# A change to a kernel

A Trainium2 kernel in Tile. Each change is traced through the code before it is run; then its result is given, and at the end why.

## The inputs

From the reference program:

~~~python
D_MODEL = 1024
BATCH = 1
SEQ = 512
DEPTH = 2
N_EVEN = (DEPTH + 1) // 2
N_ODD = DEPTH // 2
HG_HEADS = 4
HG_DK = 128
HG_DV = 128
HG_WIDTH = HG_HEADS * HG_DK
HG_CHUNK = 32
CV_CH = D_MODEL - HG_HEADS * HG_DV
CV_K = 31
IN_COLS = 4 * HG_WIDTH + 2 * CV_CH
POOL_WINDOWS = (2, 4, 8, 16)
POOL_GROUPS = len(POOL_WINDOWS)
POOL_CH = D_MODEL // POOL_GROUPS
MEM_LEN = 256
XA_HEADS = 4
XA_DH = D_MODEL // XA_HEADS
D_FF = -(-(8 * D_MODEL) // (3 * 256)) * 256
ALPHA = (2 * DEPTH) ** 0.25
BETA = (8 * DEPTH) ** -0.25
LN_EPS = 1e-5
RMS_EPS = 1e-6
N_A_LAYERS = DEPTH // 2
N_B_LAYERS = DEPTH - N_A_LAYERS
GLA_HEADS = 4
GLA_KEY_DIM = D_MODEL // 2
GLA_VAL_DIM = D_MODEL
GLA_HK = GLA_KEY_DIM // GLA_HEADS
GLA_HV = GLA_VAL_DIM // GLA_HEADS
GLA_GATE_RANK = 16
GLA_GATE_NORM = 16.0
GLA_CHUNK = 64
A_PROJ = 2 * GLA_KEY_DIM + 2 * GLA_VAL_DIM + GLA_GATE_RANK
SWA_HEAD_DIM = 64
SWA_Q_HEADS = D_MODEL // SWA_HEAD_DIM
SWA_GROUP = 8
SWA_KV_HEADS = SWA_Q_HEADS // SWA_GROUP
def setup_inputs(seed=0):
    out = dict(first_inputs(seed))
    for name, value in second_inputs(seed + 1).items():
        if name != "x":
            out[name + "_2"] = value
    return out
def setup_inputs(seed=0):
    import zlib
    import numpy as np
    out = dict(_drawn_inputs(seed))
    spreads = {}
    factors = {'lb_param': 4.502,
     'mem_ln_g': 8.0,
     'mem_ln_b': 3.469,
     'hg_norm_g': 8.0,
     'cv_b': 5.804,
     'cv_ln_g': 8.0,
     'cv_ln_b': 8.0,
     'pool_scale': 6.3,
     'a_onorm_2': 4.872,
     'kv_norm_2': 8.0,
     'b_sinks_2': 35.172,
     'ln_mlp_2': 3.784,
     'ln_final_2': 7.449}
    for name, (base, spread) in spreads.items():
        noise = np.random.default_rng([zlib.crc32(name.encode()), seed]).standard_normal(out[name].shape)
        drawn = base * np.exp(spread * noise) if base else spread * noise
        out[name] = __import__('jax').numpy.asarray(drawn.astype(out[name].dtype))
    for name, factor in factors.items():
        out[name] = (out[name] * factor).astype(out[name].dtype)
    return out
~~~

## The kernel

This version passes the check below.

~~~python
from contextlib import ExitStack, contextmanager
import numpy as np
import concourse.bass as bass
import concourse.bacc as bacc
import concourse.tile as tile
from concourse import mybir
from concourse.bass_utils import run_bass_kernel_spmd
F32 = mybir.dt.float32
F32R = mybir.dt.float32r
I32 = mybir.dt.int32
AF = mybir.ActivationFunctionType
ALU = mybir.AluOpType
AX = mybir.AxisListType
ALPHA = 4.0 ** 0.25
LN_EPS = 1e-5
RMS_EPS = 1e-6
HG_SCALE_KEYS = 128
D_FF = 2816
IDENT = 0
TRI = 128
REV = 256
POOLR = 384
NCONST = 448
TRI_B = 448
REV_B = 576
NSHAPE = 704
EACH = ((0,), (1,), (2,), (3,))
HALVES = ((0, 1), (2, 3))
BIAS_W = 384
def shape_constants():
    c = np.zeros((128, NSHAPE), np.float32)
    i = np.arange(128)
    c[:, IDENT:IDENT + 128] = np.eye(128)
    for size, tri, rev in ((32, TRI, REV), (64, TRI_B, REV_B)):
        same = (i[:, None] // size) == (i[None, :] // size)
        c[:, tri:tri + 128] = same & (i[:, None] <= i[None, :])
        c[:, rev:rev + 128] = same & (i[:, None] > i[None, :])
    for g, w in enumerate((2, 4, 8, 16)):
        c[:, POOLR + 16 * g:POOLR + 16 * g + 16] = 1.0 / np.minimum(np.arange(1, 17), w)
    return c
def bucket_onehot():
    m = np.arange(BIAS_W)
    dist = 255 - m
    n = np.maximum(dist, 0)
    large = 16 + (np.log(np.maximum(n, 1) / 16) / np.log(128 / 16) * 16).astype(np.int32)
    bucket = np.where(n < 16, n, np.minimum(large, 31)).astype(np.int32)
    valid = (dist >= 0) & (dist < 128)
    c = np.zeros((33, BIAS_W), np.float32)
    c[bucket[valid], m[valid]] = 1.0
    c[32, ~valid] = 1.0
    return c
class Net:
    def __init__(self, tc, a, ctx):
        self.tc, self.nc, self.a = tc, tc.nc, a
        pool = lambda name, bufs, **kw: ctx.enter_context(tc.tile_pool(name=name, bufs=bufs, **kw))
        self.const = pool("const", 1)
        self.wp = pool("wp", 4)
        self.rawp = pool("rawp", 3)
        self.big = pool("big", 16)
        self.work = pool("work", 2)
        self.small = pool("small", 4)
        self.mm = pool("mm", 5, space=bass.MemoryType.PSUM)
        self.aux = pool("aux", 3, space=bass.MemoryType.PSUM)
        self.n = 0
        nc = self.nc
        self.consts = self.const.tile([128, NCONST], F32, name="consts")
        nc.sync.dma_start(self.consts, a["consts"][:, :NCONST])
        self.ident = self.consts[:, IDENT:IDENT + 128]
        self.gains_T = self.const.tile([128, 40], F32, name="gains_T")
        self.half = self.const.tile([128, 8], F32, name="half")
        nc.gpsimd.memset(self.half, -0.5)
        self.r = []
        for t in range(4):
            self.r.append(self.const.tile([128, 1024], F32, name=f"r{t}"))
            nc.sync.dma_start(self.r[t], a["x"][0, t * 128:(t + 1) * 128, :])
            if t == 1:
                self.first = self.chunk(a["ab_w_in"][0], 2560)
    @contextmanager
    def later(self, by):
        p = self.tc.cur_priority
        self.tc.cur_priority = p + by
        yield
        self.tc.cur_priority = p
    def nm(self, s):
        self.n += 1
        return f"{s}_{self.n}"
    def slot(self, shape, dt=F32, name="s"):
        return self.big.tile(shape, dt, tag="big", name=self.nm(name))
    def wt(self, shape, tag, dt=F32, bufs=2):
        return self.work.tile(shape, dt, tag=tag, name=self.nm(tag), bufs=bufs)
    def st(self, shape, tag):
        if len(shape) == 3:
            return self.small.tile(shape, F32, tag="bn", name=self.nm(tag), bufs=4)
        t = self.small.tile([128, 8], F32, tag="st", name=self.nm(tag), bufs=16)
        return t[:, :shape[1]]
    def bank(self, shape):
        return self.mm.tile(shape, F32, tag="mm", name=self.nm("mm"))
    def xbank(self, shape):
        return self.aux.tile(shape, F32, tag="aux", name=self.nm("aux"))
    def bload(self, dst, ap):
        self.nc.sync.dma_start(dst, ap.unsqueeze(0).broadcast_to(list(dst.shape)))
    def bcast(self, ap, tag, width):
        t = self.work.tile([128, width], F32, tag=tag, name=self.nm(tag), bufs=2)
        self.bload(t, ap)
        return t
    def bslot(self, ap):
        t = self.slot([128, 1024], name="gain")
        self.bload(t, ap)
        return t
    def tmp(self):
        return self.wt([128, 512], "tmp", bufs=3)
    def split(self, hi, lo, src):
        self.nc.scalar.activation(hi, src, AF.Copy)
        self.nc.vector.tensor_tensor(lo, src, hi.bitcast(F32), ALU.subtract)
    def chunk(self, W, c0, w=512, k0=0, nk=8, ahead=150, gain=None):
        nc = self.nc
        units = []
        with self.tc.high_priority(offset=ahead):
            for k in range(k0, k0 + nk, 2):
                raw = self.rawp.tile([128, 2, w], F32, tag="raw", name=self.nm("raw"))
                nc.sync.dma_start(
                    raw, W[k * 128:(k + 2) * 128, c0:c0 + w].rearrange("(k p) c -> p k c", p=128))
                u = self.wp.tile([128, 2, 2, w], F32R, tag="w", name=self.nm("w"))
                if gain is None:
                    self.split(u[:, 0], u[:, 1], raw)
                else:
                    for i in range(2):
                        g = gain[:, k + i:k + i + 1]
                        nc.scalar.activation(u[:, 0, i], raw[:, i], AF.Identity, scale=g)
                        nc.vector.scalar_tensor_tensor(u[:, 1, i], raw[:, i], g, u[:, 0, i].bitcast(F32),
                                                       ALU.mult, ALU.subtract)
                units.append(u)
        return units
    def mm3(self, ps, lh, ll, rh, rl, start, stop):
        nc = self.nc
        nc.tensor.matmul(ps, lh, rh, start=start, stop=False)
        nc.tensor.matmul(ps, lh, rl, start=False, stop=False)
        nc.tensor.matmul(ps, ll, rh, start=False, stop=stop)
    def lin_a(self, xT, W, c0, evac, w=512, halves=False, width=512, **kw):
        units = kw.pop("units", None) or self.chunk(W, c0, w, **kw)
        nf = w // 128
        spans = [(0, width // 2), (width // 2, width)] if halves else [(0, width)]
        for t0, t1 in spans:
            ps = [self.bank([128, t1 - t0]) for _ in range(nf)]
            for k in range(8):
                u = units[k // 2]
                xh, xl = xT(k)
                for f in range(nf):
                    sl = slice(f * 128, f * 128 + 128)
                    self.mm3(ps[f], u[:, 0, k % 2, sl], u[:, 1, k % 2, sl],
                             xh[:, t0:t1], xl[:, t0:t1], k == 0, k == 7)
            for f in range(nf):
                evac(f, ps[f], t0, t1)
    def mm_b(self, ps, tiles, xT, units, ks, nk):
        for k in ks:
            u = units[k // 2]
            xh, xl = xT(k)
            for i, t in enumerate(tiles):
                tk = slice(t * 128, t * 128 + 128)
                self.mm3(ps[i], xh[:, tk], xl[:, tk], u[:, 0, k % 2], u[:, 1, k % 2], k == 0, k == nk - 1)
    def lin_b(self, xT, W, c0, evac, w=512, k0=0, nk=8, groups=((0, 1, 2, 3),), **kw):
        units = self.chunk(W, c0, w, k0, nk, **kw)
        for tiles in groups:
            ps = [self.bank([128, w]) for _ in tiles]
            self.mm_b(ps, tiles, xT, units, range(nk), nk)
            for i, t in enumerate(tiles):
                evac(t, ps[i])
    def pair_view(self, hi, lo):
        return lambda k: (hi[k // 4][:, k % 4, :], lo[k // 4][:, k % 4, :])
    def new_xT(self, name="xT", n=2):
        hi = [self.slot([128, 4, 512], F32R, name + "h") for _ in range(n)]
        lo = [self.slot([128, 4, 512], F32R, name + "l") for _ in range(n)]
        return hi, lo
    def transpose4(self, src):
        ps = self.xbank([128, 4, 128])
        for j in range(4):
            self.nc.tensor.transpose(ps[:, j, :], src[:, j * 128:j * 128 + 128], self.ident)
        return ps
    def to_T(self, src, hi, lo, t, half):
        ps = self.transpose4(src)
        tk = slice(t * 128, t * 128 + 128)
        self.split(hi[half][:, :, tk], lo[half][:, :, tk], ps)
    def rstd(self, var, out, eps, scale=None):
        nc = self.nc
        n = out.shape[-1]
        if scale is None:
            nc.gpsimd.tensor_scalar(out, var, eps, None, ALU.add)
        else:
            nc.gpsimd.tensor_scalar(out, var, scale, eps, ALU.mult, ALU.add)
        nc.gpsimd.tensor_tensor(out, out, self.half[:, :n], ALU.pow)
    def ln_stats(self, parts, eps=LN_EPS):
        nc = self.nc
        st = self.st([128, len(parts), 6], "bn")
        for i, p in enumerate(parts):
            nc.vector.bn_stats(st[:, i, :], p)
        mv = self.st([128, 2], "mv")
        nc.vector.bn_aggr(mv, st)
        rs = self.st([128, 1], "rs")
        self.rstd(mv[:, 1:2], rs, eps)
        return mv, rs
    def ln_tile(self, x, g, b, dst=None):
        nc = self.nc
        dst = x if dst is None else dst
        mv, rs = self.ln_stats([x[:, :512], x[:, 512:]])
        nc.vector.scalar_tensor_tensor(dst, x, mv[:, 0:1], g, ALU.subtract, ALU.mult)
        nc.vector.scalar_tensor_tensor(dst, dst, rs[:, 0:1], b, ALU.mult, ALU.add)
    def resid(self, t, ps, c0, first=False):
        r = self.r[t][:, c0:c0 + 512]
        if first:
            self.nc.vector.scalar_tensor_tensor(r, r, ALPHA, ps, ALU.mult, ALU.add)
        else:
            self.nc.vector.tensor_tensor(r, r, ps, ALU.add)
    def hgrn_mixer(self):
        nc, a = self.nc, self.a
        W = a["ab_w_in"][0]
        hi, lo = self.new_xT()
        for t in range(4):
            for half in range(2):
                self.to_T(self.r[t][:, half * 512:half * 512 + 512], hi, lo, t, half)
        xT = self.pair_view(hi, lo)
        pack1 = self.slot([128, 4, 512], name="pack1")
        pack2 = self.slot([128, 4, 512], name="pack2")
        lb, om, hg, cg = (pack1[:, i, :] for i in range(4))
        cb = pack2[:, 2, :]
        cw, cwT = pack2[:, 3, 0:128], pack2[:, 3, 128:256]
        nc.gpsimd.dma_start(cw[0:124, :], a["cv_w"][0, :, 0, :].rearrange("j (c p) -> (j c) p", p=128))
        nc.gpsimd.dma_start(cw[124:128, :], a["cv_b"][0].rearrange("(c p) -> c p", p=128))
        cps = self.xbank([128, 128])
        nc.tensor.transpose(cps, cw, self.ident)
        nc.scalar.activation(cwT, cps, AF.Copy)
        u = self.slot([128, 4, 512], name="u")
        acc = self.slot([128, 4, 512], name="acc")
        def ev_gate(f, ps, t0, t1):
            nc.scalar.activation(u[:, f, t0:t1], ps, AF.Sigmoid)
        def ev_a(f, ps, t0, t1):
            nc.vector.tensor_tensor(u[:, f, t0:t1], u[:, f, t0:t1], ps, ALU.mult)
        self.lin_a(xT, W, 2560, ev_gate, halves=True, units=self.first)
        self.lin_a(xT, W, 2048, ev_a)
        mT = self.mem_T(0)
        lbr = self.slot([128, 3, 512], name="lbr")
        nc.gpsimd.dma_start(lbr, a["lb_param"].unsqueeze(0).broadcast_to([128, 3, 512]))
        nc.vector.tensor_tensor(om, lbr[:, 0], lbr[:, 1], ALU.max)
        nc.vector.tensor_tensor(om, om, lbr[:, 2], ALU.max)
        for i in range(3):
            nc.vector.tensor_tensor(lbr[:, i], lbr[:, i], om, ALU.subtract)
        nc.scalar.activation(lbr, lbr, AF.Exp)
        nc.vector.tensor_tensor(om, lbr[:, 0], lbr[:, 1], ALU.add)
        nc.vector.tensor_tensor(om, om, lbr[:, 2], ALU.add)
        nc.vector.reciprocal(om, om)
        nc.vector.tensor_tensor(lb, lbr[:, 0], om, ALU.mult)
        nc.vector.tensor_scalar(om, lb, -1.0, 1.0, ALU.mult, ALU.add)
        lf = self.slot([128, 4, 512], name="lf")
        kt = self.slot([128, 4, 512], name="kt")
        ke = self.slot([128, 4, 512], name="ke")
        def ev_f(t, ps):
            nc.scalar.activation(lf[:, t], ps, AF.Sigmoid)
            nc.scalar.activation(kt[:, t], ps, AF.Sigmoid, scale=-1.0)
            nc.vector.tensor_tensor(lf[:, t], lf[:, t], om, ALU.mult)
            nc.vector.tensor_tensor(lf[:, t], lf[:, t], lb, ALU.add)
            nc.vector.tensor_tensor(kt[:, t], kt[:, t], om, ALU.mult)
        self.lin_b(xT, W, 512, ev_f)
        v = self.slot([128, 4, 512], name="v")
        self.lin_b(xT, W, 1024, lambda t, ps: nc.scalar.activation(v[:, t], ps, AF.Copy))
        nc.scalar.activation(lf, lf, AF.Ln)
        with self.later(3000):
            self.conv(u, acc, cwT)
        qt = self.slot([128, 4, 512], name="qt")
        dec = pack2[:, 3, 256:320].rearrange("p (t h c) -> p t h c", t=4, h=4)
        for t in range(4):
            self.cums(t, lf[:, t], kt[:, t], ke[:, t], qt[:, t], dec[:, t], TRI, REV, 32)
        self.lin_b(xT, W, 0, lambda t, ps: nc.vector.tensor_tensor(qt[:, t], qt[:, t], ps, ALU.mult))
        self.kv_k(0, mT)
        self.kv_v(0, mT)
        g = self.slot([128, 4, 512], name="g")
        self.bload(hg, a["hg_norm_g"][0])
        def ev_g(t, ps):
            nc.scalar.activation(g[:, t], ps, AF.Silu)
            nc.gpsimd.tensor_tensor(g[:, t], g[:, t], hg, ALU.mult)
        self.masked = [pack2[:, i, :].rearrange("p (h t) -> p h t", h=4) for i in range(2)]
        nc.gpsimd.memset(pack2[:, 0:2, :], 0.0)
        col = lambda x: lambda t, h: x[:, t, h * 128:h * 128 + 128]
        self.recur(qt, kt, ke, col(v), dec, TRI, 32, 128, col(qt))
        self.lin_b(xT, W, 1536, ev_g)
        yh, yl = self.new_xT("yT")
        for t in range(4):
            nc.gpsimd.tensor_tensor(qt[:, t], qt[:, t], g[:, t], ALU.mult)
            self.to_T(qt[:, t, :], yh, yl, t, 0)
        self.bload(cg, a["cv_ln_g"][0])
        self.bload(cb, a["cv_ln_b"][0])
        for t in range(4):
            ps = self.xbank([128, 4, 128])
            for f in range(4):
                nc.tensor.transpose(ps[:, f, :], acc[:, f, t * 128:t * 128 + 128], self.ident)
            pf = ps.rearrange("p a b -> p (a b)")
            mv, rs = self.ln_stats([pf])
            cu = self.tmp()
            nc.vector.scalar_tensor_tensor(cu, pf, mv[:, 0:1], cg, ALU.subtract, ALU.mult)
            nc.vector.scalar_tensor_tensor(cu, cu, rs[:, 0:1], cb, ALU.mult, ALU.add)
            nc.scalar.activation(cu, cu, AF.Silu)
            self.to_T(cu, yh, yl, t, 1)
        lg, lb_ = self.gains("ln_mix", 0)
        yT = self.pair_view(yh, yl)
        Wo = a["ab_w_out"][0]
        self.lin_b(yT, Wo, 0, lambda t, ps: self.resid(t, ps, 0, True))
        self.lin_b(yT, Wo, 512, self.tail(512, True, (lg, lb_), self.next_split()), groups=EACH)
    def gains(self, name, l):
        return self.bcast(self.a[name + "_g"][l], "w4k", 1024), self.bcast(self.a[name + "_b"][l], "w4k", 1024)
    def tail(self, c0, first, norm, nxt):
        def ev(t, ps):
            self.resid(t, ps, c0, first)
            if norm is not None:
                self.ln_tile(self.r[t], *norm)
            nxt(t)
        return ev
    def next_split(self):
        hi, lo = self.hi, self.lo = self.new_xT()
        def nxt(t):
            for half in range(2):
                self.to_T(self.r[t][:, half * 512:half * 512 + 512], hi, lo, t, half)
        return nxt
    def next_raw(self):
        self.xraw = [self.slot([128, 4, 512], name="xraw") for _ in range(2)]
        def nxt(t):
            for half in range(2):
                ps = self.transpose4(self.r[t][:, half * 512:half * 512 + 512])
                self.nc.scalar.activation(self.xraw[half][:, :, t * 128:t * 128 + 128], ps, AF.Copy)
        return nxt
    def rms_scale(self, t):
        ss = self.st([128, 1], "ss1")
        sq = self.zbuf()
        self.nc.scalar.activation(sq, self.r[t], AF.Square, accum_out=ss)
        rs = self.st([128, 1], "rs")
        self.rstd(ss, rs, RMS_EPS, 1.0 / 1024)
        return rs, sq
    def zbuf(self):
        return self.slot([128, 1024], name="z")
    def load_gains(self):
        nc, a = self.nc, self.a
        rows = self.tmp()[:40, :128]
        for i, g in enumerate((a["ln_mix_2"][0], a["ln_mix_2"][1], a["ln_mlp_2"][0], a["ln_mlp_2"][1], a["kv_norm_2"])):
            nc.gpsimd.dma_start(rows[8 * i:8 * i + 8, :], g.rearrange("(k p) -> k p", p=128))
        ps = self.xbank([128, 40])
        nc.tensor.transpose(ps, rows, self.ident[:40, :40])
        nc.scalar.activation(self.gains_T, ps, AF.Copy)
    def gain(self, i):
        return self.gains_T[:, 8 * i:8 * i + 8]
    def next_unit(self):
        hi, lo = self.hi, self.lo = self.new_xT()
        def nxt(t):
            rs, z = self.rms_scale(t)
            self.nc.scalar.activation(z, self.r[t], AF.Identity, scale=rs)
            for half in range(2):
                self.to_T(z[:, half * 512:half * 512 + 512], hi, lo, t, half)
        return nxt
    def next_out(self, g, out):
        def nxt(t):
            rs, z = self.rms_scale(t)
            self.nc.vector.scalar_tensor_tensor(z, self.r[t], rs, g, ALU.mult, ALU.mult)
            self.nc.sync.dma_start(out[0, t * 128:(t + 1) * 128, :], z)
        return nxt
    def conv(self, u, acc, cwT):
        nc = self.nc
        for lag in range(31):
            for f in range(4):
                col = cwT[:, 4 * (30 - lag) + f:4 * (30 - lag) + f + 1]
                bias = cwT[:, 124 + f:125 + f]
                src, dst = u[:, f, :512 - lag], acc[:, f, lag:]
                if lag == 0:
                    (nc.gpsimd if f == 3 else nc.vector).tensor_scalar(dst, src, col, bias, ALU.mult, ALU.add)
                elif f == 3:
                    p = self.wt([128, 512], "conv", bufs=1)[:, lag:]
                    nc.scalar.activation(p, src, AF.Identity, scale=col)
                    nc.gpsimd.tensor_tensor(dst, dst, p, ALU.add)
                else:
                    nc.vector.scalar_tensor_tensor(dst, src, col, dst, ALU.mult, ALU.add)
    def cums(self, t, lf, kt, ke, qt, dec, tri, rev, size, scale=1.0):
        nc = self.nc
        pb = self.xbank([128, 512])
        nc.tensor.matmul(pb, self.consts[:, tri:tri + 128], lf, start=True, stop=True)
        pr = self.xbank([128, 512])
        nc.tensor.matmul(pr, self.consts[:, rev:rev + 128], lf, start=True, stop=True)
        nc.scalar.activation(qt, pb, AF.Exp, scale=scale)
        nc.scalar.activation(ke, pr, AF.Exp, scale=scale)
        nc.vector.tensor_tensor(ke, ke, kt, ALU.mult)
        nc.scalar.activation(lf, pb, AF.Exp, scale=-scale)
        nc.vector.tensor_tensor(kt, kt, lf, ALU.mult)
        pd = self.transpose4(qt)
        nc.vector.tensor_copy(dec, pd[:, :, size - 1::size])
    def recur(self, qt, kt, ke, vh, dec, tri, size, dv, out):
        states = {}
        def intra(t):
            states[t] = self.advance(t, qt, kt, ke, vh, dec, states.get(t - 1), tri, size, dv)
            return states[t]
        self.staged(range(4), intra, lambda t, got: self.readout(t, got, states.get(t - 1), vh, size, dv, out))
    def advance(self, t, qt, kt, ke, vh, dec, before, tri, size, dv):
        nc = self.nc
        nch = 128 // size
        ps = self.transpose4(qt[:, t, :])
        qT = self.tmp().rearrange("p (h t) -> p h t", h=4)
        nc.scalar.activation(qT, ps, AF.Copy)
        ps = self.transpose4(kt[:, t, :])
        kT = self.tmp().rearrange("p (h t) -> p h t", h=4)
        nc.scalar.activation(kT, ps, AF.Copy)
        sc = self.xbank([128, 4, 128])
        for h in range(4):
            nc.tensor.matmul(sc[:, h, :], kT[:, h, :], qT[:, h, :], start=True, stop=True)
        P = self.masked[t % 2]
        mask = self.consts[:, tri:tri + 128].bitcast(I32).unsqueeze(1).broadcast_to([128, 4, 128])
        nc.vector.copy_predicated(P, mask, sc)
        new = self.slot([128, nch, 4, dv], name="S")
        per = 512 // dv
        for c in range(nch):
            rows = slice(c * size, c * size + size)
            for h0 in range(0, 4, per):
                d = self.xbank([128, per, dv])
                for h in range(h0, h0 + per):
                    nc.tensor.matmul(d[:, h - h0, :], ke[rows, t, h * 128:h * 128 + 128], vh(t, h)[rows, :],
                                     start=True, stop=True)
                for h in range(h0, h0 + per):
                    p = new[:, c - 1, h, :] if c else None if before is None else before[0][:, nch - 1, h, :]
                    if p is None:
                        nc.vector.tensor_copy(new[:, c, h, :], d[:, h - h0, :])
                    else:
                        nc.vector.scalar_tensor_tensor(new[:, c, h, :], p, dec[:, t, h, c:c + 1], d[:, h - h0, :],
                                                       ALU.mult, ALU.add)
        return new, qT, P
    def readout(self, t, got, before, vh, size, dv, out):
        nc = self.nc
        nch = 128 // size
        per = 512 // dv
        new, qT, P = got
        if before is None:
            zero = self.wt([128, 512], "conv", bufs=1)[:, :dv]
            nc.gpsimd.memset(zero, 0.0)
        for h0 in range(0, 4, per):
            po = self.bank([128, per, dv])
            for h in range(h0, h0 + per):
                o = po[:, h - h0, :]
                starts = [zero if before is None else before[0][:, nch - 1, h, :]]
                starts += [new[:, c, h, :] for c in range(nch - 1)]
                nc.tensor.matmul(o, P[:, h, :], vh(t, h), start=True, stop=False)
                for c in range(nch):
                    rows = slice(c * size, c * size + size)
                    nc.tensor.matmul(o[rows, :], qT[:, h, rows], starts[c], start=False, stop=True)
            ss = self.st([128, per], "ss")
            sq = self.wt([128, 512], "conv", bufs=1)[:, :dv]
            for h in range(h0, h0 + per):
                nc.scalar.activation(sq, po[:, h - h0, :], AF.Square, accum_out=ss[:, h - h0:h - h0 + 1])
            rs = self.st([128, per], "rso")
            self.rstd(ss, rs, RMS_EPS, 1.0 / dv)
            for h in range(h0, h0 + per):
                nc.scalar.activation(out(t, h), po[:, h - h0, :], AF.Identity, scale=rs[:, h - h0:h - h0 + 1])
    def mem_norm(self):
        nc, a = self.nc, self.a
        g = self.bcast(a["mem_ln_g"], "w4k", 1024)
        b = self.bcast(a["mem_ln_b"], "w4k", 1024)
        m = self.slot([128, 2, 1024], name="mem")
        nc.sync.dma_start(m, a["mem"][0].rearrange("(t p) c -> p t c", p=128))
        memT = self.slot([128, 8, 256], name="memT")
        for t in range(2):
            self.ln_tile(m[:, t, :], g, b)
            for half in range(2):
                ps = self.transpose4(m[:, t, half * 512:half * 512 + 512])
                nc.scalar.activation(memT[:, half * 4:half * 4 + 4, t * 128:t * 128 + 128], ps, AF.Copy)
        nc.sync.dma_start(a["memT"], memT)
        return memT
    def mem_T(self, l):
        nc, a = self.nc, self.a
        if l == 0:
            memT = self.mem_norm()
        else:
            memT = self.slot([128, 8, 256], name="memT")
            nc.sync.dma_start(memT, a["memT"])
        mh = self.slot([128, 8, 256], F32R, "mh")
        ml = self.slot([128, 8, 256], F32R, "ml")
        self.split(mh, ml, memT)
        return lambda k: (mh[:, k, :], ml[:, k, :])
    def kv_k(self, l, mT):
        K = self.K = self.slot([128, 8, 256], name="K")
        for c in range(2):
            self.lin_a(mT, self.a["xa_wk"][l], c * 512, lambda f, ps, t0, t1: self.nc.scalar.activation(
                K[:, c * 4 + f, :], ps, AF.Copy), width=256)
    def kv_v(self, l, mT):
        V = self.V = self.slot([128, 2, 1024], name="V")
        for c in range(2):
            self.lin_b(mT, self.a["xa_wv"][l], c * 512, lambda t, ps: self.nc.scalar.activation(
                V[:, t, c * 512:c * 512 + 512], ps, AF.Copy), groups=((0, 1),))
    def cross(self, l):
        nc, a = self.nc, self.a
        xT = self.pair_view(self.hi, self.lo)
        qh, ql = self.new_xT("q")
        Kh = self.slot([128, 8, 256], F32R, "Kh")
        Kl = self.slot([128, 8, 256], F32R, "Kl")
        Vh = self.slot([128, 2, 1024], F32R, "Vh")
        Vl = self.slot([128, 2, 1024], F32R, "Vl")
        self.split(Kh, Kl, self.K)
        self.split(Vh, Vl, self.V)
        def q_proj(c):
            def ev_q(f, ps, t0, t1):
                self.split(qh[c][:, f, t0:t1], ql[c][:, f, t0:t1], ps)
            self.lin_a(xT, a["xa_wq"][l], c * 512, ev_q, halves=(c == 0))
        def probs(c):
            ph = self.slot([128, 2, 2, 512], F32R, "ph")
            pl = self.slot([128, 2, 2, 512], F32R, "pl")
            def soft(t):
                tk = slice(t * 128, t * 128 + 128)
                sc = self.xbank([128, 2, 256])
                for j in range(2):
                    for d in range(2):
                        self.mm3(sc[:, j, :], qh[c][:, 2 * j + d, tk], ql[c][:, 2 * j + d, tk],
                                 Kh[:, 4 * c + 2 * j + d, :], Kl[:, 4 * c + 2 * j + d, :], d == 0, d == 1)
                mx = self.st([128, 2], "mx")
                nc.vector.reduce_max(mx, sc, axis=AX.X)
                nc.vector.tensor_scalar(mx, mx, -1.0 / 16, None, ALU.mult)
                e = self.tmp().rearrange("p (j m) -> p j m", j=2)
                sm = self.st([128, 2], "sm")
                for j in range(2):
                    nc.scalar.activation(e[:, j, :], sc[:, j, :], AF.Exp, bias=mx[:, j:j + 1], scale=1.0 / 16,
                                         accum_out=sm[:, j:j + 1])
                nc.vector.reciprocal(sm, sm)
                for j in range(2):
                    nc.vector.tensor_scalar(e[:, j, :], e[:, j, :], sm[:, j:j + 1], None, ALU.mult)
                return e
            def turn(t, e):
                tk = slice(t * 128, t * 128 + 128)
                ps = self.transpose4(e.rearrange("p a b -> p (a b)"))
                self.split(ph[:, :, :, tk], pl[:, :, :, tk], ps.rearrange("p (j m) t -> p j m t", j=2))
            self.staged(range(4), soft, turn)
            return ph, pl
        oh, ol = [None] * 2, [None] * 2
        def apply(c, ph, pl):
            oh[c] = self.slot([128, 4, 512], F32R, "oh")
            ol[c] = self.slot([128, 4, 512], F32R, "ol")
            for j in range(2):
                for d in range(2):
                    ps = self.bank([128, 512])
                    col = slice((2 * c + j) * 256 + d * 128, (2 * c + j) * 256 + d * 128 + 128)
                    for mt in range(2):
                        self.mm3(ps, Vh[:, mt, col], Vl[:, mt, col], ph[:, j, mt, :], pl[:, j, mt, :],
                                 mt == 0, mt == 1)
                    self.split(oh[c][:, 2 * j + d, :], ol[c][:, 2 * j + d, :], ps)
        q_proj(0)
        p0 = probs(0)
        q_proj(1)
        p1 = probs(1)
        apply(0, *p0)
        self.out_proj(a["xa_wo"][l], oh, ol, lambda: apply(1, *p1), True, self.gains("ln_xa", l), self.next_split)
    def staged(self, units, first, second):
        prev = None
        for u in units:
            got = first(u)
            if prev is not None:
                second(*prev)
            prev = (u, got)
        second(*prev)
    def out_proj(self, W, oh, ol, between, first, norm, nxt):
        oT = self.pair_view(oh, ol)
        units = self.chunk(W, 0)
        ps = [self.bank([128, 512]) for _ in range(4)]
        self.mm_b(ps, range(4), oT, units, range(4), 8)
        between()
        self.mm_b(ps, range(4), oT, units, range(4, 8), 8)
        for t in range(4):
            self.resid(t, ps[t], 0, first)
        self.lin_b(oT, W, 512, self.tail(512, first, norm, nxt()), groups=EACH)
    def pool_mixer(self):
        nc, a = self.nc, self.a
        ph, pl = self.new_xT("pool")
        sc = self.slot([128, 2, 512], name="psc").rearrange("p a b -> p (a b)")
        self.bload(sc, a["pool_scale"][0])
        for g, w in enumerate((2, 4, 8, 16)):
            x = self.xraw[g // 2][:, 2 * (g % 2):2 * (g % 2) + 2, :]
            buf = self.slot([128, 2, 2, 512], name="win")
            cur, lag, i = x, 1, 0
            while lag < w:
                nxt = buf[:, i]
                nc.gpsimd.tensor_copy(nxt[:, :, :lag], cur[:, :, :lag])
                (nc.vector if g else nc.gpsimd).tensor_tensor(nxt[:, :, lag:], cur[:, :, lag:], cur[:, :, :512 - lag], ALU.add)
                cur, lag, i = nxt, lag * 2, 1 - i
            head = self.tmp()[:, :32].rearrange("p (a b) -> p a b", a=2)
            rec = self.consts[:, POOLR + 16 * g:POOLR + 16 * g + 16].unsqueeze(1).broadcast_to([128, 2, 16])
            nc.gpsimd.tensor_tensor(head, cur[:, :, :16], rec, ALU.mult)
            nc.vector.scalar_tensor_tensor(cur, cur, 1.0 / w, x, ALU.mult, ALU.subtract)
            nc.gpsimd.tensor_tensor(cur[:, :, :16], head, x[:, :, :16], ALU.subtract)
            f = slice(2 * (g % 2), 2 * (g % 2) + 2)
            self.split(ph[g // 2][:, f, :], pl[g // 2][:, f, :], cur)
        mT = self.mT
        units = []
        with self.tc.high_priority(offset=150):
            for g in range(4):
                raw = self.rawp.tile([128, 2, 256], F32, tag="raw", name=self.nm("raw"))
                nc.sync.dma_start(raw, a["pool_w"][0, g].rearrange("(k p) c -> p k c", p=128))
                u = self.wp.tile([128, 2, 2, 256], F32R, tag="w", name=self.nm("w"))
                nc.vector.tensor_tensor(raw, raw, sc[:, g * 256:g * 256 + 256].unsqueeze(1).broadcast_to([128, 2, 256]),
                                        ALU.mult)
                self.split(u[:, 0], u[:, 1], raw)
                units.append(u)
        lg, lb = self.gains("ln_mix", 1)
        ev = self.tail(512, True, (lg, lb), self.next_split())
        for t in range(4):
            tk = slice(t * 128, t * 128 + 128)
            for c in range(2):
                ps = self.bank([128, 2, 256])
                for j in range(2):
                    for k in range(2):
                        u = units[2 * c + j]
                        self.mm3(ps[:, j, :], ph[c][:, 2 * j + k, tk], pl[c][:, 2 * j + k, tk],
                                 u[:, 0, k], u[:, 1, k], k == 0, k == 1)
                y = ps.rearrange("p a b -> p (a b)")
                if c == 0:
                    self.resid(t, y, 0, True)
                else:
                    ev(t, y)
        self.kv_v(1, mT)
    def ffn(self, l, nxt):
        nc, a = self.nc, self.a
        xT = self.pair_view(self.hi, self.lo)
        lg, lb = self.gains("ln_ffn", l)
        first = True
        for b0, bw in ((0, 1024), (1024, 1024), (2048, 768)):
            nch = -(-bw // 512)
            hh, hl = self.new_xT("hid", nch)
            for c in range(nch):
                w = min(512, bw - c * 512)
                sg = self.slot([128, 4, 512], name="sg")
                self.lin_a(xT, a["ffn_wg"][l], b0 + c * 512,
                           lambda f, ps, t0, t1: nc.scalar.activation(sg[:, f, t0:t1], ps, AF.Silu),
                           w=w, halves=(first and c == 0))
                def ev_up(f, ps, t0, t1):
                    s = sg[:, f, t0:t1]
                    nc.vector.tensor_tensor(s, s, ps, ALU.mult)
                    self.split(hh[c][:, f, t0:t1], hl[c][:, f, t0:t1], s)
                self.lin_a(xT, a["ffn_wu"][l], b0 + c * 512, ev_up, w=w)
            hT = self.pair_view(hh, hl)
            last = b0 + bw == D_FF
            kw = dict(k0=b0 // 128, nk=bw // 128)
            f0 = first
            self.lin_b(hT, a["ffn_wd"][l], 0, lambda t, ps: self.resid(t, ps, 0, f0), **kw)
            if last:
                if l == 0:
                    self.mT = self.mem_T(1)
                else:
                    self.gla_prepare()
                self.lin_b(hT, a["ffn_wd"][l], 512, self.tail(512, f0, (lg, lb), nxt()), groups=EACH, **kw)
            else:
                self.lin_b(hT, a["ffn_wd"][l], 512, lambda t, ps: self.resid(t, ps, 512, f0), **kw)
            first = False
    def gla_prepare(self):
        nc, a = self.nc, self.a
        W = a["a_w_in_2"][0]
        nc.gpsimd.dma_start(self.consts[:, TRI:TRI + 256], a["consts"][:, TRI_B:TRI_B + 256])
        pack = self.slot([128, 4, 512], name="pack")
        wg = pack[:32, 2, :]
        glT = pack[:32, 3, :]
        raw = self.rawp.tile([128, 8, 16], F32, tag="raw", name=self.nm("raw"))
        nc.gpsimd.dma_start(raw, W[:, 3072:3088].rearrange("(k p) c -> p k c", p=128))
        wz = self.slot([128, 2, 8, 128], F32R, "wz")
        nc.gpsimd.memset(wz.bitcast(F32), 0.0)
        g0 = self.gain(0).unsqueeze(2).broadcast_to([128, 8, 16])
        nc.vector.tensor_tensor(raw, raw, g0, ALU.mult)
        self.split(wz[:, 0, :, :16], wz[:, 1, :, :16], raw)
        nc.gpsimd.memset(wg, 0.0)
        nc.gpsimd.memset(glT, 1.0)
        nc.gpsimd.dma_start(wg[0:16, :], a["a_w_gk2_2"][0])
        nc.gpsimd.dma_start(wg[16:17, :], a["a_b_gk_2"])
        nc.gpsimd.memset(pack[:, 0:2, :], 0.0)
        self.pre = pack, wg, glT, wz
    def gla(self):
        nc, a = self.nc, self.a
        W = a["a_w_in_2"][0]
        xT = self.pair_view(self.hi, self.lo)
        g0 = self.gain(0)
        pack, wg, glT, wz = self.pre
        for t0 in (0, 256):
            ps = self.bank([128, 256])
            for k in range(8):
                xh, xl = xT(k)
                self.mm3(ps, wz[:, 0, k], wz[:, 1, k], xh[:, t0:t0 + 256], xl[:, t0:t0 + 256], k == 0, k == 7)
            nc.scalar.activation(glT[:16, t0:t0 + 256], ps[:16, :], AF.Copy)
        lf = self.slot([128, 4, 512], name="lf")
        for t in range(4):
            ps = self.xbank([128, 512])
            nc.tensor.matmul(ps, glT[:, t * 128:t * 128 + 128], wg, start=True, stop=True)
            e = self.tmp()
            nc.scalar.activation(e, ps, AF.Abs)
            nc.scalar.activation(e, e, AF.Exp, scale=-1.0)
            nc.scalar.activation(e, e, AF.Ln, bias=1.0)
            nc.vector.scalar_tensor_tensor(lf[:, t], ps, 0.0, e, ALU.min, ALU.subtract)
        kt = self.slot([128, 4, 512], name="kt")
        ke = self.slot([128, 4, 512], name="ke")
        qt = self.slot([128, 4, 512], name="qt")
        dec = self.consts[:, POOLR:POOLR + 32].rearrange("p (t h c) -> p t h c", t=4, h=4)
        self.lin_b(xT, W, gain=g0, c0=512, evac=lambda t, ps: nc.scalar.activation(kt[:, t], ps, AF.Copy), groups=HALVES)
        for t in range(4):
            self.cums(t, lf[:, t], kt[:, t], ke[:, t], qt[:, t], dec[:, t], TRI, REV, 64, scale=1.0 / 16)
        self.lin_b(xT, W, gain=g0, c0=0, evac=lambda t, ps: nc.vector.scalar_tensor_tensor(
            qt[:, t], ps, 128.0 ** -0.5, qt[:, t], ALU.mult, ALU.mult))
        v = [self.slot([128, 4, 512], name="v") for _ in range(2)]
        for c in range(2):
            self.lin_b(xT, W, gain=g0, c0=1024 + 512 * c, evac=lambda t, ps: nc.scalar.activation(v[c][:, t], ps, AF.Copy))
        on = self.bcast(a["a_onorm_2"][0], "w4k", 256)
        self.masked = [pack[:, i, :].rearrange("p (h t) -> p h t", h=4) for i in range(2)]
        vh = lambda t, h: v[h // 2][:, t, (h % 2) * 256:(h % 2) * 256 + 256]
        self.recur(qt, kt, ke, vh, dec, TRI, 64, 256, vh)
        g = [self.slot([128, 4, 512], name="g") for _ in range(2)]
        for c in range(2):
            def ev_g(t, ps):
                nc.scalar.activation(g[c][:, t], ps, AF.Silu)
                gv = g[c][:, t].rearrange("p (h d) -> p h d", h=2)
                nc.gpsimd.tensor_tensor(gv, gv, on.unsqueeze(1).broadcast_to([128, 2, 256]), ALU.mult)
            self.lin_b(xT, W, gain=g0, c0=2048 + 512 * c, evac=ev_g)
        yh, yl = self.new_xT("yT")
        for c in range(2):
            for t in range(4):
                nc.gpsimd.tensor_tensor(v[c][:, t], v[c][:, t], g[c][:, t], ALU.mult)
                self.to_T(v[c][:, t], yh, yl, t, c)
        yT = self.pair_view(yh, yl)
        Wo = a["a_w_out_2"][0]
        self.lin_b(yT, Wo, 0, lambda t, ps: self.resid(t, ps, 0))
        self.lin_b(yT, Wo, 512, self.tail(512, False, None, self.next_unit()), groups=EACH)
    def mlp(self, l, nxt):
        nc, a = self.nc, self.a
        xT = self.pair_view(self.hi, self.lo)
        for b in range(4):
            hh, hl = self.new_xT("hid")
            for c in range(2):
                def ev_up(f, ps, t0, t1):
                    u = self.tmp()[:, :t1 - t0]
                    nc.scalar.activation(u, ps, AF.Relu)
                    nc.vector.tensor_tensor(u, u, u, ALU.mult)
                    self.split(hh[c][:, f, t0:t1], hl[c][:, f, t0:t1], u)
                self.lin_a(xT, a["w_up_2"][l], b * 1024 + c * 512, ev_up, halves=(b == 0 and c == 0),
                           gain=self.gain(2 + l))
            hT = self.pair_view(hh, hl)
            kw = dict(k0=b * 8, nk=8)
            self.lin_b(hT, a["w_down_2"][l], 0, lambda t, ps: self.resid(t, ps, 0), **kw)
            if b == 3:
                self.lin_b(hT, a["w_down_2"][l], 512, self.tail(512, False, None, nxt()), groups=EACH, **kw)
            else:
                self.lin_b(hT, a["w_down_2"][l], 512, lambda t, ps: self.resid(t, ps, 512), **kw)
    def rel_bias(self):
        nc, a = self.nc, self.a
        tab = self.tmp()
        nc.gpsimd.memset(tab[:64, :16], -1e30)
        nc.gpsimd.dma_start(tab[:32, :16], a["rel_table_2"])
        oh = tab[:33, 128:128 + BIAS_W]
        nc.gpsimd.dma_start(oh, a["onehot"])
        ps = self.xbank([16, BIAS_W])
        nc.tensor.matmul(ps, tab[:33, :16], oh, start=True, stop=True)
        rv = self.tmp()[:16, :BIAS_W]
        nc.scalar.activation(rv, ps, AF.Copy)
        nc.gpsimd.dma_start(a["rv"], rv)
        nc.gpsimd.dma_start(a["rep"], a["rv"].unsqueeze(1).broadcast_to([16, 128, BIAS_W]))
    def swa(self):
        nc, a = self.nc, self.a
        xT = self.pair_view(self.hi, self.lo)
        free = self.consts[:, TRI:TRI + 48]
        gk, gq = self.gain(4), self.gain(1)
        sink, nsink = (free[:, i:i + 16].rearrange("p (j e i) -> p j e i", j=2, e=2) for i in (16, 32))
        for j in range(2):
            for e in range(2):
                nc.gpsimd.dma_start(sink[:, j, e, :], a["b_sinks_2"][0, 8 * j + e:8 * j + 8:2].unsqueeze(0).broadcast_to([128, 4]))
        nc.vector.tensor_scalar(nsink, sink, -1.0, None, ALU.mult)
        kd = self.slot([128, 4, 2, 2, 64], name="kd")
        vz = [self.slot([128, 4, 2, 192], F32R, "vz") for _ in range(2)]
        for z in vz:
            nc.gpsimd.memset(z.bitcast(F32), 0.0)
        def ev_kv(t, ps):
            pk = ps[:, 0:128].rearrange("p (j d) -> p j d", j=2)
            for e in range(2):
                nc.scalar.activation(kd[:, t, :, e, :], pk, AF.Copy)
            self.split(vz[0][:, t, :, 64:128], vz[1][:, t, :, 64:128],
                       ps[:, 128:256].rearrange("p (j d) -> p j d", j=2))
        self.lin_b(xT, a["w_kv_2"], 0, ev_kv, w=256, groups=HALVES, gain=gk)
        K = self.slot([128, 2, 2, 512], F32R, "K")
        for j in range(2):
            ps = self.xbank([128, 4, 128])
            for t in range(4):
                nc.tensor.transpose(ps[:, t, :], kd[:, t, j].rearrange("p e d -> p (e d)"), self.ident)
            self.split(K[:, j, 0, :], K[:, j, 1, :], ps.rearrange("p t q -> p (t q)"))
        qh, ql = [None] * 2, [None] * 2
        oh, ol = [None] * 2, [None] * 2
        def q_proj(j):
            qh[j] = self.slot([128, 4, 512], F32R, "qh")
            ql[j] = self.slot([128, 4, 512], F32R, "ql")
            self.lin_a(xT, a["b_w_q_2"][0], 512 * j, lambda f, ps, t0, t1: self.split(
                qh[j][:, f, t0:t1], ql[j][:, f, t0:t1], ps), gain=gq)
        def attend(j):
            bias = self.load_bias(j)
            oh[j] = self.slot([128, 4, 512], F32R, "oh")
            ol[j] = self.slot([128, 4, 512], F32R, "ol")
            self.swa_heads(j, qh[j], ql[j], K, vz, bias, sink, nsink, oh[j], ol[j])
        self.ring = [self.slot([128, 2, 2, 4, 128], F32R, "pT") for _ in range(2)]
        q_proj(0)
        attend(0)
        q_proj(1)
        with self.later(-60):
            attend(1)
        Wo = a["b_w_out_2"][0]
        self.out_proj(Wo, oh, ol, lambda: None, False, None, self.next_unit)
    def load_bias(self, j):
        rep = self.a["rep"]
        bias = self.slot([128, 2, 4, 256], name="bias")
        for e in range(2):
            src = bass.AP(rep.tensor, rep.offset + (8 * j + e) * 128 * BIAS_W + 127,
                          [[BIAS_W - 1, 128], [2 * 128 * BIAS_W, 4], [1, 256]])
            self.nc.gpsimd.dma_start(bias[:, e], src)
        return bias
    def swa_heads(self, j, qh, ql, K, vz, bias, sink, nsink, oh, ol):
        nc = self.nc
        po = {}
        def keys(t):
            k0 = max(t - 1, 0) * 128
            return (k0, 0, 256) if t else (k0, 128, 128)
        def soft(u):
            t, e = u
            tk = slice(t * 128, t * 128 + 128)
            k0, off, n = keys(t)
            rows = slice(64 * e, 64 * e + 64)
            s = self.wt([128, 4, 256], "w4k", bufs=2)
            for i in range(0, 4, 2):
                ps = self.xbank([128, 2, 256])
                for d in range(2):
                    self.mm3(ps[:, d, :], qh[rows, i + d, tk], ql[rows, i + d, tk],
                             K[rows, j, 0, k0:k0 + 256], K[rows, j, 1, k0:k0 + 256], True, True)
                nc.vector.scalar_tensor_tensor(s[:, i:i + 2, :n], ps[:, :, :n], 0.125,
                                               bias[:, e, i:i + 2, off:off + n], ALU.mult, ALU.add)
            mx = self.st([128, 4], "mx4")
            nc.vector.reduce_max(mx, s[:, :, :n], axis=AX.X)
            nc.vector.scalar_tensor_tensor(mx, mx, -1.0, nsink[:, j, e], ALU.mult, ALU.min)
            sm = self.st([128, 4], "sm4")
            for h in range(4):
                nc.scalar.activation(s[:, h, :n], s[:, h, :n], AF.Exp, bias=mx[:, h:h + 1],
                                     accum_out=sm[:, h:h + 1])
            nc.vector.tensor_tensor(mx, mx, sink[:, j, e], ALU.add)
            nc.scalar.activation(mx, mx, AF.Exp)
            nc.vector.tensor_tensor(sm, sm, mx, ALU.add)
            nc.vector.reciprocal(sm, sm)
            for h in range(4):
                nc.vector.tensor_scalar(s[:, h, :n], s[:, h, :n], sm[:, h:h + 1], None, ALU.mult)
            return s
        def apply(u, s):
            t, e = u
            tk = slice(t * 128, t * 128 + 128)
            k0, off, n = keys(t)
            nk = n // 128
            p = self.ring[e]
            for kt in range(nk):
                ps = self.xbank([128, 4, 128])
                for i in range(4):
                    nc.tensor.transpose(ps[:, i, :], s[:, i, kt * 128:kt * 128 + 128], self.ident)
                self.split(p[:, 0, kt], p[:, 1, kt], ps)
            if e == 0:
                po[t] = self.bank([128, 4, 128])
            c = slice(64, 192) if e == 0 else slice(0, 128)
            for kt in range(nk):
                kb = k0 // 128 + kt
                self.mm3(po[t], vz[0][:, kb, j, c], vz[1][:, kb, j, c], p[:, 0, kt], p[:, 1, kt],
                         kt == 0 and e == 0, kt == nk - 1 and e == 1)
            if e == 1:
                self.split(oh[:, :, tk], ol[:, :, tk], po[t])
        self.staged([(t, e) for t in range(4) for e in range(2)], soft, apply)
def body(tc, a, out, stop=None):
    nc = tc.nc
    a = dict(a)
    a["rv"] = nc.dram_tensor("rv", (16, BIAS_W), F32, kind="Internal").ap()
    a["rep"] = nc.dram_tensor("rep", (16, 128, BIAS_W), F32, kind="Internal").ap()
    a["memT"] = nc.dram_tensor("memT", (128, 8, 256), F32, kind="Internal").ap()
    with ExitStack() as ctx:
        net = Net(tc, a, ctx)
        def dump():
            for t in range(4):
                nc.sync.dma_start(out[0, t * 128:(t + 1) * 128, :], net.r[t])
        net.hgrn_mixer()
        if stop == "mix0":
            return dump()
        net.cross(0)
        if stop == "xa0":
            return dump()
        net.ffn(0, net.next_raw)
        if stop == "ffn0":
            return dump()
        net.kv_k(1, net.mT)
        net.load_gains()
        net.pool_mixer()
        if stop == "mix1":
            return dump()
        net.cross(1)
        if stop == "xa1":
            return dump()
        net.ffn(1, net.next_unit)
        if stop == "ffn1":
            return dump()
        net.gla()
        if stop == "gla":
            return dump()
        net.mlp(0, net.next_unit)
        if stop == "mlp0":
            return dump()
        net.rel_bias()
        net.swa()
        if stop == "swa":
            return dump()
        net.mlp(1, lambda: net.next_out(net.bslot(a["ln_final_2"]), out))
_INS = [
    "x", "mem", "lb_param", "mem_ln_g", "mem_ln_b", "ab_w_in", "hg_norm_g", "cv_w", "cv_b", "cv_ln_g", "cv_ln_b",
    "ab_w_out", "pool_w", "pool_scale", "ln_mix_g", "ln_mix_b", "xa_wq", "xa_wk", "xa_wv", "xa_wo", "ln_xa_g",
    "ln_xa_b", "ffn_wg", "ffn_wu", "ffn_wd", "ln_ffn_g", "ln_ffn_b", "a_w_in_2", "a_w_gk2_2", "a_b_gk_2",
    "a_onorm_2", "a_w_out_2", "kv_norm_2", "w_kv_2", "b_w_q_2", "b_sinks_2", "b_w_out_2", "rel_table_2",
    "ln_mix_2", "ln_mlp_2", "w_up_2", "w_down_2", "ln_final_2",
]
def kernel(**inputs):
    nc = bacc.Bacc("TRN2", target_bir_lowering=False, num_devices=1)
    arrays = {name: np.ascontiguousarray(inputs[name]) for name in _INS}
    arrays["consts"] = shape_constants()
    arrays["onehot"] = bucket_onehot()
    aps = {name: nc.dram_tensor(f"in_{name}", v.shape, mybir.dt.from_np(v.dtype), kind="ExternalInput").ap()
           for name, v in arrays.items()}
    out = nc.dram_tensor("out_y", (1, 512, 1024), F32, kind="ExternalOutput").ap()
    with tile.TileContext(nc, schedule_with_timeline_sim=True) as tc:
        body(tc, aps, out)
    r = run_bass_kernel_spmd(nc, [{f"in_{name}": v for name, v in arrays.items()}], core_ids=[0])
    return r.results[0]["out_y"]
~~~

## The check

Each version is built for the chip and then run in the instruction-level simulator with its race detector on. The run must end, and the outputs must be finite and agree with the reference within bounds. A version can fail by a data race, a semaphore race, a deadlock, NaN or inf, wrong values, a read of memory that it has not written, or a refusal by the build. The simulator fills memory that was never written with NaN and refuses most reads of bytes that still belong to an earlier tile. Tile gives a tile its slot at its first write; tiles of one tag take their slots in the order in which the code first writes them, while other ready work may be reordered; a deadlock over slots is found when the kernel is built.

## Change 1, to the kernel above

~~~diff
--- before.py
+++ after.py
@@ -388,10 +388,11 @@
         nc.vector.tensor_copy(dec, pd[:, :, size - 1::size])
     def recur(self, qt, kt, ke, vh, dec, tri, size, dv, out):
         states = {}
+        po = self.bank([128, 512 // dv, dv])
         def intra(t):
             states[t] = self.advance(t, qt, kt, ke, vh, dec, states.get(t - 1), tri, size, dv)
             return states[t]
-        self.staged(range(4), intra, lambda t, got: self.readout(t, got, states.get(t - 1), vh, size, dv, out))
+        self.staged(range(4), intra, lambda t, got: self.readout(t, got, states.get(t - 1), vh, size, dv, out, po))
     def advance(self, t, qt, kt, ke, vh, dec, before, tri, size, dv):
         nc = self.nc
         nch = 128 // size
@@ -424,16 +425,15 @@
                         nc.vector.scalar_tensor_tensor(new[:, c, h, :], p, dec[:, t, h, c:c + 1], d[:, h - h0, :],
                                                        ALU.mult, ALU.add)
         return new, qT, P
-    def readout(self, t, got, before, vh, size, dv, out):
+    def readout(self, t, got, before, vh, size, dv, out, po):
         nc = self.nc
         nch = 128 // size
         per = 512 // dv
         new, qT, P = got
         if before is None:
-            zero = self.wt([128, 512], "conv", bufs=1)[:, :dv]
+            zero = self.wt([128, 256], "w4k", bufs=2)[:, :dv]
             nc.gpsimd.memset(zero, 0.0)
         for h0 in range(0, 4, per):
-            po = self.bank([128, per, dv])
             for h in range(h0, h0 + per):
                 o = po[:, h - h0, :]
                 starts = [zero if before is None else before[0][:, nch - 1, h, :]]
@@ -808,7 +808,7 @@
         return bias
     def swa_heads(self, j, qh, ql, K, vz, bias, sink, nsink, oh, ol):
         nc = self.nc
-        po = {}
+        po = self.bank([128, 4, 128])
         def keys(t):
             k0 = max(t - 1, 0) * 128
             return (k0, 0, 256) if t else (k0, 128, 128)
@@ -850,15 +850,13 @@
                 for i in range(4):
                     nc.tensor.transpose(ps[:, i, :], s[:, i, kt * 128:kt * 128 + 128], self.ident)
                 self.split(p[:, 0, kt], p[:, 1, kt], ps)
-            if e == 0:
-                po[t] = self.bank([128, 4, 128])
             c = slice(64, 192) if e == 0 else slice(0, 128)
             for kt in range(nk):
                 kb = k0 // 128 + kt
-                self.mm3(po[t], vz[0][:, kb, j, c], vz[1][:, kb, j, c], p[:, 0, kt], p[:, 1, kt],
+                self.mm3(po, vz[0][:, kb, j, c], vz[1][:, kb, j, c], p[:, 0, kt], p[:, 1, kt],
                          kt == 0 and e == 0, kt == nk - 1 and e == 1)
             if e == 1:
-                self.split(oh[:, :, tk], ol[:, :, tk], po[t])
+                self.split(oh[:, :, tk], ol[:, :, tk], po)
         self.staged([(t, e) for t in range(4) for e in range(2)], soft, apply)
 def body(tc, a, out, stop=None):
     nc = tc.nc
~~~

### Trace

1. The diff, hunk by hunk.
 - `recur`: adds `po = self.bank([128, 512 // dv, dv])` (tag "mm", 5 buffers, 2 KiB per partition) and passes it to every `readout`.
 - `readout`: takes `po` and drops the bank per `h0`. `zero` moves from tag "conv" (1 buffer) to `self.wt([128, 256], "w4k", bufs=2)[:, :dv]`.
 - `swa_heads`: the dict `po = {}` becomes one bank `[128, 4, 128]`. The allocation at `e == 0` goes, and `mm3` and `split` use `po` directly.

2. Shapes. In `hgrn_mixer`, dv=128 gives `[128, 4, 128]` with per=4 and one `h0` trip. In `gla`, dv=256 gives `[128, 2, 256]` with per=2 and trips h0=0 and 2. `po[:, h - h0, :]` uses indices 0..3 or 0..1. Both shapes are 2048 bytes per partition, one bank. The views fit.

3. Does reusing one bank across t lose or mix sums in `hgrn_mixer`? For t=0, h=0, `matmul(o, P[:, h, :], vh(t, h), start=True, stop=False)` writes all 128 partitions of columns 0..127. Four row matmuls with `start=False` then add, c=0..3. For h=1, `start=True` clears the written bits of the whole bank on all quadrants, but head 0 is complete by then. The Trainium skill's PSUM page says only bits are cleared, not data, so head 0's values survive for the readers. At t=1 the first matmul starts again and overwrites the stale t=0 values. Each head's region is started before it is accumulated, and t=3 does the same. The sums are right.

4. Who orders t=1's first matmul after t=0's readers? The readers are `activation(sq, po[:, h - h0, :], AF.Square, ...)` and `activation(out(t, h), po[:, h - h0, :], AF.Identity, ...)`. They access the same tile, so Tile records write-after-read edges and makes the semaphores. Same-bank accesses by two engines inside one tensor are serialized as well. This costs overlap between TensorE and ScalarE but leaves no bank collision.

5. `gla`, readout(0): h0=0 writes heads 0 and 1, then squares, `rstd`, and Identity writes into `v[0]`. At h0=2 the matmuls must wait for those Identity reads of `po`. Could that close a cycle with a slot? With `zero` in the single "conv" slot it would have: `sq` of h0=0 would need `zero` released, `zero` is last read by the h0=2 matmuls, and those now wait for h0=0's readers. The diff puts `zero` in "w4k", so `sq` waits only for earlier "conv" tiles. The chain is h0=0 matmuls, Square, `rstd`, Identity, h0=2 matmuls, release of `zero`. No edge points backwards.

6. "w4k" in `hgrn_mixer`, in first-write order: `mem_norm`'s g and b, then `zero`, then `gains("ln_mix", 0)`. The last readers of g and b are the `ln_tile` calls in `mem_norm`, which need nothing from `recur`, so `zero` gets a slot. At most the ln gain can take the other slot while `zero` lives. The bias load waits for `zero`'s release in readout(0), which does not need the gains. Closed.

7. "w4k" in `gla`: ffn(1)'s lg and lb, then `on`, then `zero`, then the `s` tiles of `swa`. `on` takes one slot and lives until the last `ev_g`, after `recur`. `zero` needs the second, which frees once lg and lb are both past ffn(1)'s tail. That tail produces `self.r` and the inputs of `gla`, so it does not wait on `gla`. Two live tiles, two buffers. `s` comes later, when both are gone; `staged` keeps at most two `s` tiles live. The tag's slot is already 4096 bytes from `bcast(..., 1024)`, and 1024 bytes fit with no growth.

8. Is `zero` written before its read, over the whole read range? `nc.gpsimd.memset(zero, 0.0)` covers `[:, :dv]`, dv=128 or 256, and `starts[0]` is the same view, used as the moving operand over 128 partitions. It is SBUF fp32, legal for GpSimd and TensorE. For t≥1, `before` is not None and `zero` is not touched. Closed by the memset.

9. Tag "conv" in `hgrn_mixer`: the convolution's `p` tiles come first in code order, under `later(3000)`. `sq` waits for the last of them. The convolution reads `u`, `acc` and `cwT`, none of which come from `recur`. Readout(0)'s matmuls can now fill `po` earlier and hold it until `sq` gets its slot. `advance` uses only `xbank`, so a held `po` does not block it. Its tmp slots (3) hold qT of t and t+1 plus one kT; advance(2) waits for readout(0)'s reads of qT, which need no `sq`. At t=1 the matmuls wait for t=0's Identity, which waits for the convolution; still acyclic.

10. "mm" slots around `recur`. `po` gets its bank at readout(0)'s first matmul, after all banks of `kv_v` (in `gla`, of the v projection) have been first written. Next in order are the four banks of the g projection. 1+4=5 buffers, and those four release through their own evacuations. The "big" tiles S of t-1 and t keep the same lifetimes in code order, since the reads still sit in readout(t).

11. `swa_heads`, by hand. apply((0,0)): nk=1, kt=0, start is true, stop false; `vz` slice 64:192 writes all 128 partitions. apply((0,1)): slice 0:128, start false, adds, stop true; then `split(oh[:, :, tk], ol[:, :, tk], po)`. apply((1,0)): nk=2, kt=0 starts, kt=1 adds. apply((1,1)) adds twice and stops. t=3 follows the same pattern. Does any t+1 write come between t's e=0 and e=1? `staged` calls `apply` in list order (t,0),(t,1),(t+1,0), and `soft` uses `xbank` only. The groups never interleave.

12. Inside `mm3` with start true, `matmul(ps, lh, rh, start=start...)` covers all 512 columns, then two adds. The next t's start overwrites everything, so no residue remains. `split` reads `po` on ScalarE and again on VectorE; both are accessors of the tile, so the (t+1,0) matmul waits for both.

13. Slots in `swa`: attend(0)'s `po`, q_proj(1)'s four banks, then attend(1)'s `po`, then out_proj's four. `self.later(-60)` alters priority, but the first writes stay in code order. q_proj(1)'s banks release through `split` independently of attend(1). out_proj's four plus attend(1)'s `po` make 5; `mm_b` over range(4, 8) waits for `oh[1]`, whose `po` already has its slot. No cycle over banks. `apply` only reads the name `po`, so the closure resolves.

14. Forecast. The riskiest change is the shared `po` in `gla` between h0=0 and h0=2, which would lock with a one-slot `zero`; the line `zero = self.wt([128, 256], "w4k", bufs=2)[:, :dv]` closes it. Reuse across t is closed by `start=True` and by Tile's edges on one tile. No fault was found; the expected cost is time only. A small doubt remains over the scheduler's handling of slots.

Verdict before the run: it passes the check (chance of passing: 92 in 100).

### Result

The version passed the check.

## Why change 1 passed

A near version deadlocked:

~~~text
DeadlockException: Deadlock detected!
Tile conv_1356_10869 (needed by I-10870, InstActivation from kernel.py::448) is waiting for a slot of tag 'conv' of pool 'work' (bufs=1); all of that tag's slots are held by conv_1354_10860.
Tile tmp_1364_10904 (needed by I-10905, InstActivation from kernel.py::404) is waiting for a slot of tag 'tmp' of pool 'work' (bufs=3); all of that tag's slots are held by tmp_1335_10783, tmp_1345_10824, tmp_1362_10897.
Tile mm_1421_11230 (needed by I-11234, InstMatmult from kernel.py::136) is waiting for a slot of tag 'mm' of pool 'mm' (bufs=5); all of that tag's slots are held by mm_1333_10777, mm_1409_11094, mm_1410_11095, mm_1411_11096, mm_1412_11097.
[cut]
~~~

From that version to this one:

~~~diff
--- before.py
+++ after.py
@@ -432,5 +432,5 @@
         new, qT, P = got
         if before is None:
-            zero = self.wt([128, 512], "conv", bufs=1)[:, :dv]
+            zero = self.wt([128, 256], "w4k", bufs=2)[:, :dv]
             nc.gpsimd.memset(zero, 0.0)
         for h0 in range(0, 4, per):
~~~

The weak point is `readout(0)` in `gla`, where `per = 512 // dv` is 2 and the `h0` loop runs twice on one `po`. The h0=2 matmuls must wait for the h0=0 Square and Identity reads of `po`, and at t=0 they also read `zero`. The h0=0 Square cannot start before `sq` has the single "conv" slot. With `zero` in "w4k", `sq` does not depend on `zero`'s release. "w4k" has two buffers: `on` holds one until the last `ev_g`, and `zero` gets the other once the `ffn(1)` gains are gone.

The near version put `zero` in "conv". Counting `nm` calls from `mm_1333` as `po` gives `conv_1354` as `zero`, `conv_1356` as the h0=0 `sq`, and `tmp_1335`, `tmp_1345`, `tmp_1362` as qT of t=0, 1, 2. The three extra names of a second `h0` trip (`ss`, `sq`, `rs`) are needed to reach `tmp_1362`, so the place is `gla`. The message shows `sq` waiting for `zero`. The stuck h0=2 matmuls keep qT of t=0, so kT of t=2 (`tmp_1364`) waits; `po` and four later banks, likely the first g projection's, block `mm_1421`.

The rule is in the code and message: a tile's slot is freed only after its last access, read or write, and, when no other slot of the tag can come free, that access must not depend on the tile waiting for it.

On a chip. No chip run of this version is shown, and a pass in the simulator leaves that open.

The trace in hindsight. The forecast was right. Step 5 decided it: it predicted the near version's cycle exactly, that `sq` would need `zero` released while `zero` "is last read by the h0=2 matmuls", and closed it by the move to "w4k". Step 7 supplied the other half, two live tiles for two buffers. The result settles, for the simulator, step 14's doubt over slot handling, along with the bank count 1+4=5 in step 10 and the reuse of one `po` in `swa_heads`. Step 9's tmp argument was made for `hgrn_mixer` only; in `gla` the three tmp slots held qT of t=0, 1, 2 in the near version, a consequence of the same cycle.

To carry over. When a PSUM tile allocated per loop trip becomes one shared tile, list every tile read in a later trip and check that no reader of the earlier trip needs that tile's slot, above all in a tag with `bufs=1`. Run it at the shape where the loop has more than one trip.
